# A change to a kernel

A Trainium2 kernel in raw Bass. Each change is traced through the code before it is run; then its result is given, and at the end why.

## The inputs

From the reference program:

~~~python
D_MODEL = 1024
BATCH = 1
SEQ = 512
DEPTH = 2
DEC_BATCH = 8
DEC_SEQ = 1
PAST_LEN = 4096
PAGE_SIZE = 128
CHUNK = 128
A_GROUPS = 4
D_A = D_MODEL // 2
A_GROUP_DIM = D_A // A_GROUPS
D_B = D_MODEL // 2
CONV_B_WIDTH = 3
D_C = D_MODEL // 2
CONV_C_WIDTH = 31
N_BRANCHES = 3
D_BR = D_MODEL // 2
D_IN = 2 * D_A + 3 * D_B + 2 * D_C + N_BRANCHES * D_MODEL
N_KEYS = 128
N_EXPERTS = N_KEYS * N_KEYS
PEER_HEADS = 8
PEER_TOPK = 16
D_KEY = 256
D_KEY_HALF = D_KEY // 2
PEER_BLOCK = 128
EPS = 1e-6
kernel_name = "gated_branch_chunkmlp_shortconv_conformer_peer_decode"
_drawn_inputs = setup_inputs
def setup_inputs(seed: int = 0) -> dict:
    key = jax.random.key(seed)
    ks = jax.random.split(key, 30)
    f32 = jnp.float32
    nrm = lambda k, shape, s: jax.random.normal(k, shape, f32) * s
    return {
        "x_prompt": nrm(ks[0], (BATCH, SEQ, D_MODEL), 1.0),
        "x_sample": nrm(ks[1], (DEC_BATCH, DEC_SEQ, D_MODEL), 1.0),
        "c_prompt": nrm(ks[2], (BATCH, D_MODEL), 1.0),
        "c_sample": nrm(ks[3], (DEC_BATCH, D_MODEL), 1.0),
        "state_conv_b": nrm(ks[4], (DEPTH, DEC_BATCH, CONV_B_WIDTH - 1, D_B), 0.5),
        "state_conv_c": nrm(ks[5], (DEPTH, DEC_BATCH, CONV_C_WIDTH - 1, D_C), 0.5),
        "norm_g": 1.0 + nrm(ks[6], (DEPTH, 2, D_MODEL), 0.1),
        "final_g": 1.0 + nrm(ks[7], (D_MODEL,), 0.1),
        "ada_w": nrm(ks[8], (DEPTH, D_MODEL, 6 * D_MODEL), 0.5 * D_MODEL ** -0.5),
        "ada_b": nrm(ks[9], (DEPTH, 6 * D_MODEL), 0.05),
        "w_in": nrm(ks[10], (DEPTH, D_MODEL, D_IN), D_MODEL ** -0.5),
        "ln_a_g": 1.0 + nrm(ks[11], (DEPTH, D_A), 0.1),
        "ln_a_b": nrm(ks[12], (DEPTH, D_A), 0.1),
        "w_spatial": nrm(ks[13], (DEPTH, A_GROUPS, CHUNK, CHUNK), CHUNK ** -0.5),
        "b_spatial": 1.0 + nrm(ks[14], (DEPTH, A_GROUPS, CHUNK), 0.1),
        "conv_b_w": nrm(ks[15], (DEPTH, CONV_B_WIDTH, D_B), CONV_B_WIDTH ** -0.5),
        "conv_c_w": nrm(ks[16], (DEPTH, CONV_C_WIDTH, D_C), CONV_C_WIDTH ** -0.5),
        "conv_c_b": nrm(ks[17], (DEPTH, D_C), 0.1),
        "ln_c_g": 1.0 + nrm(ks[18], (DEPTH, D_C), 0.1),
        "ln_c_b": nrm(ks[19], (DEPTH, D_C), 0.1),
        "w_branch": nrm(ks[20], (DEPTH, N_BRANCHES, D_BR, D_MODEL), D_BR ** -0.5),
        "w_out": nrm(ks[21], (DEPTH, D_MODEL, D_MODEL), D_MODEL ** -0.5),
        "peer_w_query": nrm(ks[22], (DEPTH, D_MODEL, PEER_HEADS * D_KEY), D_MODEL ** -0.5),
        "peer_sub_keys": nrm(ks[23], (DEPTH, PEER_HEADS, 2, N_KEYS, D_KEY_HALF), D_KEY_HALF ** -0.5),
        "peer_u": nrm(ks[24], (DEPTH, N_EXPERTS, D_MODEL), D_MODEL ** -0.5),
        "peer_v": nrm(ks[25], (DEPTH, N_EXPERTS, D_MODEL), PEER_HEADS ** -0.5),
    }
def setup_inputs(seed=0):
    import zlib
    import numpy as np
    out = dict(_drawn_inputs(seed))
    spreads = {}
    factors = {'b_spatial': 2.833, 'ln_c_g': 2.865, 'ln_c_b': 3.403}
    for name, (base, spread) in spreads.items():
        noise = np.random.default_rng([zlib.crc32(name.encode()), seed]).standard_normal(out[name].shape)
        drawn = base * np.exp(spread * noise) if base else spread * noise
        out[name] = __import__('jax').numpy.asarray(drawn.astype(out[name].dtype))
    for name, factor in factors.items():
        out[name] = (out[name] * factor).astype(out[name].dtype)
    return out
~~~

## The kernel

This version passes the check below. Parts that the changes do not touch are left out, as marked.

~~~python
from contextlib import ExitStack
import concourse.bass as bass
from concourse import mybir
F32 = mybir.dt.float32
F32R = mybir.dt.float32r
U32 = mybir.dt.uint32
ALU = mybir.AluOpType
ACT = mybir.ActivationFunctionType
AX_X = mybir.AxisListType.X
P = 128
D = 1024
KC = D // P
SEQ = 512
NS = 8
T = SEQ + NS
HT = T // 2
H1P = SEQ - HT
NC = 1 + NS
DEPTH = 2
BC = 4
WB, WC = 3, 31
EPS = 1e-6
NMOD = 6 * KC
HEADS, TOPK = 8, 16
HP = 2 * HEADS
NBLK = 128
ND = 392
GT = T - ND
RT_TOK, RT_N = 98, 4
# ... lines 30 to 32 left out
GB = 56
GBN = ND // GB
NSUB = ND // GS
PICKS = HEADS * TOPK
ROWS = 5
NEG = -3.0e38
T_V, T_U, T_B, T_C, T_BB, T_BR, T_O, T_Q, T_EU, T_ED = 0, 4, 8, 16, 24, 28, 64, 72, 88, 216
NT = T_ED + NBLK
RAW_PER_SLOT = NT // 4
# ... lines 42 to 57 stand in the diff
NM = M_ED + NBLK
G_BR, G_O, G_Q, G_EU, G_ED = 24, 72, 80, 96, 224
NG = G_ED // 2
G_FROM = ROUTED * PIECES
G_END = G_FROM + NSUB
# ... lines 63 to 70 left out
assert [k for b in range(NBLK) for k in adds_at(b)] == list(range(PICKS))
# ... lines 72 to 83 left out
        self.eng, self.sem, self.n = eng, sem, 0
# ... lines 85 to 97 left out
UPDATE_ORDER = (4, 5, 6, 7, 0, 1, 2, 3)
def build(nc, stream, x_t, c_t, final_g, ada_params, params, hist_b, hist_c, sub_keys,
          y_out, v_out, hb_p, hb_s, hc_p, hc_s):
    hidden_dram = nc.dram_tensor("hidden_dram", (P, NBLK, ND), F32).ap()
    gate_dram = nc.dram_tensor("gate_dram", (GBN, P, NBLK, GB), F32).ap()
    hid_tok = nc.dram_tensor("hid_tok", (P, NBLK, GT), F32).ap()
    rows_v = stream.rearrange("l n p k m -> (l n p) (k m)")
    hid_elems = hid_tok.rearrange("p j t -> (p j t)").unsqueeze(1)
    stream = stream.rearrange("l n p k m -> (l n) p k m")
    with ExitStack() as ctx:
        def sb(stack, name, shape, dt=F32):
            return stack.enter_context(nc.sbuf_tensor(name, shape, dt))
        def sem(name):
            return ctx.enter_context(nc.semaphore(name))
        raw = sb(ctx, "raw", [P, 4, KC, P])
        w_hi = sb(ctx, "w_hi", [P, 4, KC, P], F32R)
        w_lo = sb(ctx, "w_lo", [P, 4, KC, P], F32R)
        a_hi = sb(ctx, "a_hi", [P, KC * T], F32R)
        a_lo = sb(ctx, "a_lo", [P, KC * T], F32R)
        x = sb(ctx, "x", [P, KC, T])
        par = sb(ctx, "par", [P, NPAR])
        ada_par = sb(ctx, "ada_par", [P, DEPTH, NMOD + 2 * KC])
        ada_row = sb(ctx, "ada_row", [NC, 512])
        cond_silu = sb(ctx, "cond_silu", [P, KC, NC])
        mod = sb(ctx, "mod", [P, NMOD, NC])
        mod_scale = sb(ctx, "mod_scale", [P, 2, KC, NC])
        fin_g = sb(ctx, "fin_g", [P, KC])
        ident = sb(ctx, "ident", [P, P])
# ... lines 126 to 131 stand in the diff
        first = ExitStack()
        cond = sb(first, "cond", [P, KC, NC])
        iota_u = sb(first, "iota_u", [P, P], U32)
        own_row_u = sb(first, "own_row_u", [P, 1], U32)
        first.close()
# ... lines 137 to 158 left out
        ada_raw = sb(trunk, "ada_raw", [P, 2, KC, P])
# ... lines 160 to 177 left out
        acc_tok = sb(peer, "acc_tok", [P, D])
# ... lines 179 to 217 left out
        gate_buf = sb(gs, "gate_buf", [P, NBLK, GB])
# ... lines 219 to 222 left out
        hid_in01 = sb(down, "hid_in01", [P, 2, 4, ND])
        gate_in01 = sb(down, "gate_in01", [P, 2, GBN, 4 * GB])
# ... lines 225 to 229 left out
        third.close()
        peer.close()
        pg = ctx.enter_context(nc.psum_tensor("pg", [P, 2, 2, 512], F32))
        pm = ctx.enter_context(nc.psum_tensor("pm", [P, 4, 512], F32))
        raw_in = [sem(f"raw_in{s}") for s in range(4)]
# ... lines 235 to 240 stand in the diff
        passed = sem("passed")
        silu_ready = sem("silu_ready")
        ada_used, ada_row_ready, ada_prod, mod_taken = (sem(n) for n in ("ada_used", "ada_row_ready", "ada_prod", "mod_taken"))
        sq_ready, sq_used = sem("sq_ready"), sem("sq_used")
        std_ready, nb_ready, hi_of_nb, a_part = (sem(n) for n in ("std_ready", "nb_ready", "hi_of_nb", "a_part"))
# ... lines 246 to 248 left out
        v_prod, v_gelu, v_stats, v_std, v_ready = (sem(n) for n in ("v_prod", "v_gelu", "v_stats", "v_std", "v_ready"))
# ... lines 250 to 261 left out
        x_mid, x_upd, x_smp = sem("x_mid"), sem("x_upd"), sem("x_smp")
# ... lines 263 to 272 left out
        down_done, smp_prod = sem("down_done"), sem("smp_prod")
        down_in = [sem(f"down_in{b}") for b in range(3)]
        gated, ghi_ready, g_ready = sem("gated"), sem("ghi_ready"), sem("g_ready")
        y_fin, y_done = sem("y_fin"), sem("y_done")
        counts_from_one = [mod_taken, lo_ready, *pg_free, s_prod, s_copied, *hid_out, g_out, rt_ready, rt_prod]
        counts_from_two = [g_free, g_prod]
        own_act, own_dve, own_pool = sem("own_act"), sem("own_dve"), sem("own_pool")
# ... lines 280 to 286 left out
        def gated_parts(g):
            if g % 2:
                return tuple(t[:, 0:4 * ND].rearrange("p (j t) -> p j t", j=4) for t in (a_hi, a_lo))
            return h_hi0, h_lo0
        def group_in(g):
            return (hid_in2, gate_in2) if g % 3 == 2 else (hid_in01[:, g % 3], gate_in01[:, g % 3])
        def bank(d):
            return pg[:, d // 2, d % 2] if d < 4 else pm[:, d - 4]
        def samples(t):
# ... lines 296 to 303 stand in the diff
        def _(sp):
            for count in counts_from_one:
                sp.sem_inc(count, 1)
            for count in counts_from_two:
# ... lines 308 to 310 left out
            for b in range(FIRST_BATCHES):
                sp.dma_start(first_tiles[b], stream[4 * b:4 * b + 4].rearrange("n p k m -> p n k m")).then_inc(first_in[b], 16)
# ... lines 313 to 316 left out
            def load(l, r, s):
                sp.dma_start(raw[:, s], stream[bass.ds(l * (NMOD + NT) + r, 1)].rearrange("o p k m -> p (o k) m")
                             ).then_inc(raw_in[s], 16)
            for l in range(DEPTH):
                if l == 0:
                    sp.dma_start(fin_g[:, :], final_g).then_inc(fin_in, 16)
                    sp.wait_ge(ada_used, 4)
                for s in range(4):
                    if l:
                        sp.wait_ge(lo_ready, l * NT + (s - 3) + 1)
                    load(l, NMOD + s, s)
                with sp.Fori(1, (T_EU + 8) // 4) as i:
                    for s in range(4):
                        sp.wait_ge(lo_ready, l * NT + i * 4 + (s - 3) + 1)
                        load(l, i * 4 + (NMOD + s), s)
                with sp.Fori(0, NBLK // 4) as i:
                    for s in range(4):
                        sp.wait_ge(lo_ready, l * NT + i * 4 + (T_EU + 8 + s - 3) + 1)
                        load(l, i * 4 + (NMOD + T_EU + 8 + s), s)
                        sp.wait_ge(hid_ready, l * NBLK + i * 4 + (s + 1))
                        sp.dma_start(hidden_dram[:, bass.ds(i * 4 + s, 1), :].rearrange("p o t -> p (o t)"), hid[:, s, 0:ND]).then_inc(hid_out[s], 16)
                        sp.dma_start(hid_tok[:, bass.ds(i * 4 + s, 1), :].rearrange("p o t -> p (o t)"), hid[:, s, ND:T]).then_inc(hid_out[s], 16)
                with sp.Fori((T_ED + 8) // 4, NT // 4) as i:
                    for s in range(4):
                        sp.wait_ge(lo_ready, l * NT + i * 4 + (s - 3) + 1)
                        load(l, i * 4 + (NMOD + s), s)
# ... lines 343 to 347 left out
        def _(pool):
            own = Steps(pool, own_pool)
            own.do(pool.memset(ident[:, :], 0.0))
            own.do(pool.memset(ones[:, :], 1.0))
            own.do(pool.memset(eps_t[:, :], EPS))
            own.do(pool.memset(base_v[:, :], float((NMOD + T_ED) * P)))
# ... lines 354 to 356 left out
            own.do(pool.affine_select(out=ident[:, :], in_=ident[:, :], compare_op=ALU.not_equal, fill=1.0,
# ... lines 358 to 363 left out
            for l in range(DEPTH):
                if l:
                    pool.wait_ge(x_upd, l * KC)
                    pool.wait_ge(x_smp, l)
                pool.sem_inc(passed, 1)
# ... lines 369 to 374 left out
                if l == 0:
                    pool.wait_ge(ada_used, 4 * FIRST_BATCHES)
# ... lines 377 to 381 left out
                pool.sem_inc(passed, 1)
# ... lines 383 to 388 left out
                pool.sem_inc(passed, 1)
                pool.dma_start(v_out[bass.ds(l, 1)].rearrange("o s d -> (o s) d"), v_tok[P - NS:P, 4, :]).then_inc(early_out, 16)
                pool.wait_ge(cin_ready, l + 1)
                pool.sem_inc(passed, 1)
# ... lines 393 to 396 left out
                pool.sem_inc(passed, 1)
# ... lines 398 to 411 left out
                pool.sem_inc(passed, 1)
                pool.dma_start(keys[:, :, :], sub_keys[bass.ds(l, 1)].rearrange("o p h n -> p (o h) n")).then_inc(keys_in, 16)
                def gather_row(k):
                    pool.wait_ge(row_used, l * PICKS + (k + 1))
                    pool.sem_inc(passed, 1)
# ... lines 417 to 427 left out
                pool.sem_inc(passed, 1)
# ... lines 429 to 433 left out
                for s in range(4):
                    pool.wait_ge(hid_out[s], (l + 1) * (32 * NBLK // 4) + 1)
                pool.sem_inc(passed, 1)
# ... lines 437 to 442 left out
            pool.wait_ge(early_out, DEPTH * 16 * (2 + BC))
            pool.wait_ge(late_out, DEPTH * 16 * (1 + BC))
        @block.scalar
        def _(act):
# ... lines 447 to 451 left out
            def read_product(l, m, g, dst, func, **kw):
                act.wait_ge(prod, l * NM + m)
                for h in range(2):
                    own.do(act.activation(dst(h), pg[:, g % 2, h, 0:HT], func, **kw))
                own.settle()
                act.sem_inc(pg_free[g % 2], 1)
            def square(l, base, n):
                k = n if base else UPDATE_ORDER[n]
                if n >= 2:
                    act.wait_ge(sq_used, l * (2 * KC) + (base * KC + n - 1))
                if l and base == 0:
                    act.wait_ge(x_upd, (l - 1) * KC + n + 1)
                    if n == 0:
                        act.wait_ge(x_smp, l)
                act.activation(sq[:, n % 2, :], x[:, k, :], ACT.Square).then_inc(sq_ready, 1)
            def std(l, base, scale):
# ... lines 468 to 473 stand in the diff
                act.sem_inc(ada_row_ready, 1)
# ... lines 475 to 484 stand in the diff
                    ada_rows(b)
            def modulate(l, w):
                shift = 3 * KC * w
                nth = (l * 2 + w) * (KC + 1)
# ... lines 489 to 497 left out
            act.wait_ge(cond_in, 16)
            act.wait_ge(consts, 1)
            own.link(act.activation(cond_silu[:, :, :], cond[:, :, :], ACT.Silu))
            act.sem_inc(silu_ready, 1)
# ... lines 502 to 509 stand in the diff
                    for n in range(4):
                        square(l, 0, n)
                    ada_rows(2)
                    for n in range(4, KC):
                        square(l, 0, n)
                    split(l, 0, 0)
                    split(l, 0, 1)
                    ada_rows(3)
# ... lines 518 to 529 stand in the diff
                    if t < 4:
                        act.wait_ge(v_prod, l * 4 + (t + 1))
                    else:
                        act.wait_ge(prod, l * NM + 4)
                    own.link(act.activation(v_tok[:, t, :], pm[:, t % 4, :], ACT.Gelu_apprx_tanh))
# ... lines 535 to 538 left out
                own.link(act.activation(v_rstd[:, :], v_mv[:, :, 1], ACT.Sqrt, bias=eps_t[:, 0:1]))
                act.sem_inc(v_std, 1)
                for c in range(BC):
                    ada_before(l, T_U + c)
                    read_product(l, T_U + c + 1, c, lambda h, c=c: ys[:, 1, c, h * HT:(h + 1) * HT], ACT.Gelu_apprx_tanh)
                    split(l, 2, c)
                    ada_after(l, T_U + c)
                act.sem_inc(u_ready, 1)
                for c in range(BC):
# ... lines 548 to 554 left out
                    ada_after(l, n)
# ... lines 556 to 558 left out
                    ada_after(l, n + 1)
                for c in range(BC):
# ... lines 561 to 567 left out
                    if c == 0:
                        act.wait_ge(vt_prod, l + 1)
                        for g in range(BC):
                            own.do(act.copy(vs_t[:, g, :], pm[:, 0, g * P + P - NS:g * P + P]))
# ... lines 572 to 575 left out
                for c in range(BC):
# ... lines 577 to 579 left out
                    ada_after(l, T_BB + c)
# ... lines 581 to 583 left out
                for b in range(3):
                    for step in range(12):
                        n = T_BR + 12 * b + step
# ... lines 587 to 600 left out
                        ada_after(l, n)
# ... lines 602 to 612 left out
                        if b == 1 and step == 10:
                            act.wait_ge(c_sqsum, (l + 1) * BC)
                            for h in range(2):
                                own.do(act.activation(rstd[:, h * HT:(h + 1) * HT], pm[:, 2 + h, 0:HT], ACT.Sqrt,
# ... lines 617 to 623 left out
                                                      bias=p_("ln_c_b")[:, c:c + 1], scale=p_("ln_c_g")[:, c:c + 1]))
                            own.settle()
                            act.sem_inc(src_ready, 1)
                    own.restart()
                for k in range(KC):
# ... lines 629 to 634 stand in the diff
                    split(l, 0, T_O + 4 + k)
                    ada_after(l, T_O + k)
                    act.wait_ge(x_mid, l * KC + (k + 1))
# ... lines 638 to 643 stand in the diff
                    act.wait_ge(s_prod, l * HP + i * 4 + (s + 1) + 1)
                    act.wait_ge(s_used, l * (HP + 2) + i * 4 + (s + 1))
                    b = 2 * (s % 2)
                    own.do(act.copy(score[0:RT_TOK, s % 2, 0:4, :], pm[0:RT_TOK, b, :].rearrange("p (t n) -> p t n", t=4)))
                    own.do(act.copy(score[:, s % 2, 4, :], pm[:, b + 1, 0:P]))
# ... lines 649 to 667 left out
                def load_group(g):
                    hid_to, gate_to = group_in(g)
                    act.sem_inc(passed, 1)
# ... lines 671 to 673 left out
                def take_gates(n):
# ... lines 675 to 678 left out
                    for q in range(2):
                        own.do(act.copy(gate_buf[:, :, t0 + 4 * q:t0 + 4 * q + 4],
                                        pm[:, 2 * (n % 2) + q, :].rearrange("p (t j) -> p j t", t=4)))
                    own.settle()
                    act.sem_inc(g_free, 1)
                    if n % (GB // GS) == GB // GS - 1:
                        act.sem_inc(passed, 1)
                        act.dma_start(gate_dram[n // (GB // GS)].rearrange("p j t -> p (j t)"),
                                      gate_buf[:, :, :].rearrange("p j t -> p (j t)")).then_inc(g_out, 16)
                for block in range(NBLK):
                    s = block % 4
                    act.wait_ge(hid_out[s], (l * (NBLK // 4) + block // 4) * 32 + 1)
# ... lines 691 to 693 left out
                    if block < G_FROM:
# ... lines 695 to 700 left out
                        if k == PIECES - 1 and t:
                            act.wait_ge(rt_prod, l * RT_N + t + 1)
                            own.link(act.copy(rt[:, :, (t - 1) * RT_TOK:t * RT_TOK],
                                              pm[:, 0, 0:3 * RT_TOK].rearrange("p (c t) -> p c t", c=3)))
# ... lines 705 to 710 left out
                    if block == G_END + 4:
                        act.wait_ge(g_out, (l + 1) * (16 * GBN) + 1)
                        for s in range(4):
                            act.wait_ge(hid_out[s], (l * (NBLK // 4) + 2) * 32 + 1)
                        load_group(0)
                        load_group(1)
                    if block == NBLK - 5:
# ... lines 718 to 720 left out
                for block in range(NBLK - 4 if l == DEPTH - 1 else NBLK):
                    act.wait_ge(prod, l * NM + (M_ED + block + 1))
                    split_m(T_ED + 4 + block)
                    if block == 0:
                        for s in range(4):
                            act.wait_ge(hid_out[s], (l + 1) * (32 * NBLK // 4) + 1)
                        load_group(2)
# ... lines 728 to 736 stand in the diff
        @block.vector
        def _(dve):
            own = Steps(dve, own_dve)
            tt = dve.tensor_tensor
            def split(l, m, s):
                dve.wait_ge(hi_ready, l * NT + m + 1)
# ... lines 743 to 755 left out
            def norm(l, w):
# ... lines 757 to 769 left out
                own.link(tt(of_samples, of_samples, mod_scale[:, w, :, 1:NC], ALU.mult))
                own.link(tt(of_samples, of_samples, mod[:, at:at + KC, 1:NC], ALU.add))
# ... lines 772 to 780 left out
            def take_ada(b):
                layer, n = divmod(b, BATCHES)
                dve.wait_ge(ada_prod, b + 1)
                own.link(tt(mod[:, 4 * n:4 * n + 4, :], ada_bank(b)[:, 0:4 * NC].rearrange("p (m c) -> p m c", c=NC),
                            spread(ada_par[:, layer, 4 * n:4 * n + 4], NC, 4), ALU.add))
                dve.sem_inc(mod_taken, 1)
            def ada_taken(l, w):
                for b in batches_at(l, w - 2):
                    take_ada(b)
            def scale_of(l, w):
                at = KC + 3 * KC * w
                own.link(dve.tensor_scalar(mod_scale[:, w], mod[:, at:at + KC, :], 1.0, None, ALU.add))
                own.link(tt(mod_scale[:, w], mod_scale[:, w], spread(ada_par[:, l, NMOD + w * KC:NMOD + (w + 1) * KC], NC, KC), ALU.mult))
            dve.wait_ge(consts, 1)
            dve.wait_ge(ada_par_in, 16)
            for l in range(DEPTH):
                if l == 0:
                    for b in range(FIRST_BATCHES - 1):
                        take_ada(b)
                    split(l, 0, 0)
                    split(l, 1, 1)
                    take_ada(FIRST_BATCHES - 1)
                    scale_of(l, 0)
                    dve.wait_ge(x_in, 16)
# ... lines 805 to 810 stand in the diff
                    own.link(dve.bn_stats(v_stat[:, t, :], v_tok[:, t, :]))
                    own.link(dve.bn_aggr(v_mv[:, t, :], v_stat[:, t, :]))
                dve.sem_inc(v_stats, 1)
                dve.wait_ge(par_in, (l + 1) * (16 * (1 + 2 * BC)))
# ... lines 815 to 818 left out
                for c in range(BC):
                    ada_taken(l, T_U + c)
# ... lines 821 to 829 left out
                def times_factor(l, n, c, wide, narrow, w, count):
# ... lines 831 to 833 left out
                    own.do(tt(wide[:, c, w - 1:w - 1 + HT], pg[:, g, 0, 0:HT], fac[:, c % 2, 0:HT], ALU.mult))
                    own.do(tt(wide[:, c, w - 1 + HT:w - 1 + SEQ], pg[:, g, 1, 0:H1P], fac[:, c % 2, HT:SEQ], ALU.mult))
                    own.do(tt(narrow[:, c, :, w - 1], pg[:, g, 1, H1P:HT], fac[:, c % 2, SEQ:T], ALU.mult))
# ... lines 837 to 839 left out
                for c in range(BC):
# ... lines 841 to 843 left out
                    ada_taken(l, n)
                    ada_taken(l, n + 1)
# ... lines 846 to 860 left out
                def mix(l, g, first):
                    dve.wait_ge(mix_prod, l * BC + (first + 1))
                    own.link(tt(mix_t[:, :].rearrange("p (c t) -> p c t", c=4), pm[:, g, :].rearrange("p (c t) -> p c t", c=4),
# ... lines 864 to 898 left out
                for c in range(BC):
                    take(l, T_BB + c + 1)
                    ada_taken(l, T_BB + c)
                    for h in range(2):
                        s_ = slice(h * HT, (h + 1) * HT)
                        own.do(tt(ys[:, 0, c, s_], pg[:, c % 2, h, 0:HT], ys[:, 0, c, s_], ALU.mult))
# ... lines 905 to 909 left out
                def centre_c():
                    dve.wait_ge(c_sum, l + 1)
                    for h in range(2):
                        own.do(dve.tensor_scalar(mean[:, h * HT:(h + 1) * HT], pm[:, h, 0:HT], 1.0 / 512, None, ALU.mult))
# ... lines 914 to 926 left out
                for b in range(3):
                    for step in range(12):
                        n = T_BR + 12 * b + step
                        if not (step < 4 or 6 <= step < 10):
                            q = (step - 4) if step < 6 else step - 8
                            for d in (2 * q, 2 * q + 1):
# ... lines 933 to 935 left out
                                for h in range(2):
                                    s_ = slice(h * HT, (h + 1) * HT)
                                    own.do(tt(merged[:, d, s_] if b == 0 else sig[:, d % 4, s_], pg[:, m % 2, h, 0:HT],
# ... lines 939 to 946 left out
                        ada_taken(l, n)
# ... lines 948 to 969 left out
                for k in range(KC):
                    gate = mod[:, 2 * KC + k, :]
                    take(l, M_O + k + 1)
                    own.do(tt(tmp8[:, :], pg[:, k % 2, 1, H1P:HT], gate[:, 1:NC], ALU.mult))
                    for h, a, b_, ta, tb in PARTS:
                        own.do(dve.scalar_tensor_tensor(out=x[:, k, ta:tb], in0=pg[:, k % 2, h, a:b_], scalar=gate[:, 0:1],
                                                        in1=x[:, k, ta:tb], op0=ALU.mult, op1=ALU.add))
                    own.settle()
                    own.link(tt(x[:, k, SEQ:T], x[:, k, SEQ:T], tmp8[:, :], ALU.add))
                    release(k)
# ... lines 980 to 990 stand in the diff
                    dve.sem_inc(passed, 1)
                    tiles = [(t, slice(0, RT_TOK if t < RT_N else P)) for t in range(ROUTED)]
                    for t, r in tiles:
                        own.do(dve.max(pick_v[r, s, t, 0:8], score[r, s % 2, t, :]))
# ... lines 995 to 1020 left out
                dve.sem_inc(passed, 1)
                def route_piece(t, k):
# ... lines 1023 to 1064 left out
                    if k == 11:
# ... lines 1066 to 1072 left out
                        else:
                            own.link(dve.scalar_tensor_tensor(out=at_f[:, :], in0=picked[:, 0, :], scalar=float(NBLK), in1=picked[:, 1, :],
# ... lines 1075 to 1094 left out
                def gated_lo(g):
# ... lines 1096 to 1098 left out
                    dve.sem_inc(g_ready, 1)
                def add_row(k):
                    v = rows[:, k % ROWS, :]
                    dve.wait_ge(row_in[k % ROWS], row_turns(l, k) * 16)
                    if k == 0:
                        dve.tensor_scalar(acc_tok[:, :], v, coef[:, 0:1], None, ALU.mult).then_inc(row_used, 1)
                    else:
                        dve.wait_ge(row_used, l * PICKS + k + ROWS)
                        dve.scalar_tensor_tensor(out=acc_tok[:, :], in0=v, scalar=coef[:, k:k + 1], in1=acc_tok[:, :],
# ... lines 1108 to 1112 left out
                for block in range(NBLK):
# ... lines 1114 to 1118 left out
                    if block == G_FROM - 1:
# ... lines 1120 to 1122 left out
                        dve.sem_inc(passed, 1)
                        one_hots(0)
                    if block == NBLK - 5:
                        gate_times_hidden(0)
                    if block == NBLK - 2:
# ... lines 1128 to 1130 left out
                for block in range(NBLK):
                    g, j = divmod(block, 4)
                    if block + 4 < NBLK:
# ... lines 1134 to 1144 left out
                if l + 1 < DEPTH:
                    split(l + 1, 0, 0)
                    split(l + 1, 1, 1)
                    own.do(dve.tensor_scalar(base_v[:, :], base_v[:, :], float((NMOD + NT) * P), None, ALU.add))
                for n, d in enumerate(UPDATE_ORDER):
                    dve.wait_ge(down_done, l * KC + n + 1)
                    dve.scalar_tensor_tensor(out=x[:, d, 0:SEQ], in0=bank(d)[:, 0:SEQ], scalar=mod[:, 5 * KC + d, 0:1],
                                             in1=x[:, d, 0:SEQ], op0=ALU.mult, op1=ALU.add).then_inc(x_upd, 1)
                    if n == 1:
                        dve.wait_ge(smp_prod, l + 1)
                        own.link(tt(tmp64[:, :, :], pm[:, 0, 0:KC * 32].rearrange("p (d t) -> p d t", d=KC)[:, :, 32 - NS:32],
                                    mod[:, 5 * KC:6 * KC, 1:NC], ALU.mult))
# ... lines 1157 to 1160 left out
            root(2 * DEPTH)
# ... lines 1162 to 1165 left out
        def _(pe):
            def both(outs, w, a, first, last):
# ... lines 1168 to 1170 left out
                for h in range(2):
                    mm = pe.matmul(outs[h], w[1], a[h][0], start=False, stop=last)
                return mm
            def weights(l, m):
                pe.wait_ge(lo_ready, l * NT + m + 1 + 1)
# ... lines 1176 to 1179 left out
            def product(parity, s, rhs, ks=range(KC)):
                outs = [pg[:, parity, h, 0:HT] for h in range(2)]
                for n, k in enumerate(ks):
                    mm = both(outs, (w_hi[:, s, k, :], w_lo[:, s, k, :]), [rhs(n, h) for h in range(2)], n == 0, n == len(ks) - 1)
                mm.then_inc(prod, 1)
            def square_sum(l, base, k):
                pe.wait_ge(sq_ready, l * (2 * KC) + (base * KC + k + 1))
                for h in range(2):
                    mm = pe.matmul(pm[:, h, 0:HT], ones[:, :], sq[:, k % 2, h * HT:(h + 1) * HT], start=k == 0, stop=k == KC - 1)
                mm.then_inc(sq_used, 1)
            def first_ada(b):
                pe.wait_ge(first_in[b], 16)
                if b >= 2:
                    pe.wait_ge(mod_taken, b)
                for k in range(KC):
                    mm = pe.matmul(ada_bank(b)[0:NC, :], cond_silu[:, k, :], first_tiles[b][:, :, k, :], start=k == 0, stop=k == KC - 1)
# ... lines 1196 to 1206 stand in the diff
                pe.wait_ge(ada_row_ready, b + 1)
                pe.sem_inc(passed, 1)
                for s in range(4):
                    mm = pe.transpose(ada_bank(b)[:, s * NC:(s + 1) * NC], ada_row[:, s * P:(s + 1) * P], ident[0:NC, 0:NC])
                mm.then_inc(ada_prod, 1)
            def ada_step(l, w):
                for b in batches_at(l, w - 1):
                    ada_turn(b)
                for g in tiles_at(l, w):
                    ada_tile(g)
            pe.wait_ge(consts, 1)
            pe.wait_ge(silu_ready, 1)
            for l in range(DEPTH):
                if l == 0:
                    for b in range(FIRST_BATCHES):
                        first_ada(b)
                        ada_turn(b)
                        if b in (1, 2):
                            for n in range(4 * b - 4, 4 * b):
                                square_sum(l, 0, n)
                else:
                    pe.wait_ge(x_upd, (l - 1) * KC + 2)
# ... lines 1229 to 1234 stand in the diff
                    hi, lo = w_hi[:, :, k, :], w_lo[:, :, k, :]
                    out = pm[:, t % 4, :]
                    pe.matmul(out, a_hi[:, tok], hi, start=k == 0, stop=False)
                    pe.matmul(out, a_hi[:, tok], lo, start=False, stop=False)
                    return pe.matmul(out, a_lo[:, tok], hi, start=False, stop=k == KC - 1)
                weights(l, 3)
                pe.wait_ge(std_ready, l * 4 + 2)
                for k in range(KC):
                    pe.wait_ge(a_part, l * (2 * KC) + k + 1)
                    for t in range(4):
# ... lines 1245 to 1259 stand in the diff
                pe.wait_ge(v_ready, l + 1)
                pe.wait_ge(mask_done, l + 1)
                pe.wait_ge(mod_taken, l * BATCHES + (FIRST_BATCHES + 3) + 1)
                for g in range(BC):
                    mm = pe.transpose(pm[:, 0, g * P:(g + 1) * P], v_tok[:, 4, g * P:(g + 1) * P], ident[:, :])
                mm.then_inc(vt_prod, 1)
                for g in (1, 2, 3):
                    for c in range(4):
                        mm = pe.matmul(pm[:, g, c * P:(c + 1) * P], v_tok[:, c, g * P:(g + 1) * P],
                                       p_("w_s")[:, g * P:(g + 1) * P], start=True, stop=True)
                    mm.then_inc(mix_prod, 1)
# ... lines 1271 to 1276 left out
                for c in range(4):
                    mm = pe.matmul(pm[:, 0, c * P:(c + 1) * P], v_tok[:, c, 0:P], p_("w_s")[:, 0:P], start=True, stop=True)
                mm.then_inc(mix_prod, 1)
                pe.wait_ge(glu_ready, l + 1)
                for s in range(4):
# ... lines 1282 to 1284 left out
                    ada_step(l, T_BB + s)
                for b in range(3):
                    for step in range(12):
                        s = step % 4
                        weights(l, T_BR + 12 * b + step)
# ... lines 1290 to 1306 left out
                        ada_step(l, T_BR + 12 * b + step)
                        if b == 1 and step == 6:
                            pe.wait_ge(conv_ready, l + 1)
                            for c in range(BC):
                                for h in range(2):
                                    mm = pe.matmul(pm[:, h, 0:HT], ones[:, :], ys[:, 2, c, h * HT:(h + 1) * HT], start=c == 0, stop=c == BC - 1)
                            mm.then_inc(c_sum, 1)
                        if b == 1 and step == 9:
                            pe.wait_ge(mod_taken, (l + 1) * BATCHES + 1)
                            for c in range(BC):
                                pe.wait_ge(c_sq, l * BC + (c + 1))
                                for h in range(2):
                                    mm = pe.matmul(pm[:, 2 + h, 0:HT], ones[:, :], sq[:, c % 2, h * HT:(h + 1) * HT], start=c == 0, stop=c == BC - 1)
                                mm.then_inc(c_sqsum, 1)
                pe.wait_ge(merged_split, l + 1)
                for k in range(KC):
                    weights(l, T_O + k)
                    buffer(l, G_O // 2 + k // 2, k % 2)
                    product(k % 2, k % 4, chunk)
# ... lines 1326 to 1333 stand in the diff
                    pe.wait_ge(s_copied, l * HP + i * 4 + (s - 1 if s >= 1 else 0) + 1)
                    k = keys[:, bass.ds(i * 4 + s, 1), :].rearrange("p o n -> p (o n)")
                    b = 2 * (s % 2)
                    for t in range(RT_N):
                        pe.matmul(pm[0:RT_TOK, b, t * P:(t + 1) * P], q_t[:, s % 2, t * RT_TOK:(t + 1) * RT_TOK], k, start=True, stop=True)
                    pe.matmul(pm[:, b + 1, 0:P], q_t[:, s % 2, ND:T], k, start=True, stop=True).then_inc(s_prod, 1)
# ... lines 1340 to 1342 left out
                for k in range(KC):
                    pe.wait_ge(a_part, l * (2 * KC) + KC + k + 1)
                    for s in range(2):
                        mm = both([pg[:, s, h, 0:HT] for h in range(2)], (w_hi[:, s, k, :], w_lo[:, s, k, :]),
# ... lines 1347 to 1355 stand in the diff
                    product(s % 2, s, chunk)
                    scores(l, 0, s - 1)
                scores(l, 0, 3)
                with pe.Fori(1, HP // 4) as i:
                    for s in range(4):
# ... lines 1361 to 1363 left out
                        if s:
                            scores(l, i, s - 1)
                    scores(l, i, 3)
# ... lines 1367 to 1370 left out
                def gates(l, i, n):
# ... lines 1372 to 1374 left out
                    for t in range(GS):
                        for z in range(2):
                            mm = pe.matmul(pm[:, 2 * (n % 2) + t // 4, (t % 4) * P:(t % 4 + 1) * P], one_i[:, n % 2, t, :],
                                           one_j[:, n % 2, z, t, :], start=z == 0, stop=z == 1)
                    mm.then_inc(g_prod, 1)
# ... lines 1380 to 1382 left out
                with pe.Fori(0, RT_N) as i:
# ... lines 1384 to 1387 left out
                    for c in range(3):
                        mm = pe.transpose(pm[:, 0, c * RT_TOK:(c + 1) * RT_TOK], picked[0:RT_TOK, c, :], ident[0:RT_TOK, 0:RT_TOK])
                    mm.then_inc(rt_prod, 1)
                pe.wait_ge(rt_ready, (l + 1) * RT_N + 1)
                pe.sem_inc(passed, 1)
# ... lines 1393 to 1397 left out
                    up(l, 0, G_FROM + n)
                    gates(l, 0, n)
                for k in range(G_END, -(-G_END // 4) * 4):
                    up(l, 0, k)
# ... lines 1402 to 1407 stand in the diff
                        pe.wait_ge(g_ready, l * 32 + i * 2 + (b + 1))
                    hi, lo = gated_parts(b)
# ... lines 1410 to 1415 stand in the diff
                        mm = pe.matmul(out, w_lo[:, j, d, :], hi[:, j, :], start=False, stop=last)
                        if last:
                            turned_n = SEQ - ND
                            pe.transpose(bank(d)[:, ND:SEQ], acc_tok[0:turned_n, d * P:(d + 1) * P], ident[0:turned_n, 0:turned_n]
                                         ).then_inc(down_done, 1)
                    mm.then_inc(prod, 1)
# ... lines 1422 to 1424 left out
                pe.sem_inc(passed, 1)
# ... lines 1426 to 1428 left out
                with pe.Fori(1, 15) as i:
                    for b in range(2):
                        for j in range(4):
                            down_block(l, i, j, b)
# ... lines 1433 to 1442 stand in the diff
                square_sum(DEPTH, 0, n)
def _lay_out(i, np):
    L = DEPTH
    def tiles(w):
# ... lines 1447 to 1452 left out
    stream = np.empty((L, NMOD + NT, P, KC, P), np.float32)
    params = np.empty((L, P, NPAR), np.float32)
    for l in range(L):
        s = stream[l]
        s[0:NMOD] = tiles(i["ada_w"][l])
        t = s[NMOD:]
        w_in = tiles(i["w_in"][l])
        u, v, hb, bb, cb, ac, gc = (w_in[4 * n:4 * n + 4] for n in range(7))
        t[T_V:T_V + 4], t[T_U:T_U + 4] = v, u
        t[T_B:T_C:2], t[T_B + 1:T_C:2] = hb, cb
        t[T_C:T_BB:2], t[T_C + 1:T_BB:2] = gc, ac
        t[T_BB:T_BR] = bb
        for b, r in enumerate((1, 0, 2)):
            n = T_BR + 12 * b
# ... lines 1467 to 1469 left out
        t[T_O:T_Q] = tiles(i["w_out"][l])
        t[T_Q:T_EU] = tiles(i["peer_w_query"][l])
        t[T_EU:T_ED] = i["peer_u"][l].reshape(P, NBLK, KC, P).transpose(1, 3, 2, 0)
        t[T_ED:NT] = i["peer_v"][l].reshape(P, NBLK, KC, P).transpose(1, 0, 2, 3)
# ... lines 1474 to 1489 left out
    return {
        "stream": stream, "x_t": channels(tokens), "c_t": channels(cond), "final_g": channels(i["final_g"]),
# ... lines 1492 to 1496 left out
_OUTS = {
    "y_out": (P, KC, T), "v_out": (DEPTH, NS, 512), "hb_p": (DEPTH, P, BC, WB - 1), "hb_s": (DEPTH, P, BC, NS, WB - 1),
    "hc_p": (DEPTH, P, BC, WC - 1), "hc_s": (DEPTH, P, BC, NS, WC - 1),
}
def kernel(**inputs):
# ... lines 1502 to 1514 left out
    return (np.ascontiguousarray(y[:SEQ]).reshape(1, SEQ, D), np.ascontiguousarray(y[SEQ:]).reshape(NS, 1, D),
            np.asarray(r["v_out"]).reshape(DEPTH, NS, 1, 512), rows(r["hb_p"])[:, None], rows(r["hb_s"]),
            rows(r["hc_p"])[:, None], rows(r["hc_s"]))
~~~

## The check

Each version is built for the chip and then run in the instruction-level simulator with its race detector on. The run must end, and the outputs must be finite and agree with the reference within bounds. A version can fail by a data race, a semaphore race, a deadlock, NaN or inf, wrong values, a read of memory that it has not written, or a refusal by the build. The simulator fills memory that was never written with NaN and refuses most reads of bytes that still belong to an earlier tile.

## Change 1, to the kernel above

~~~diff
--- before.py
+++ after.py
@@ -42,16 +42,23 @@
 BATCHES = NMOD // 4
 FIRST_BATCHES = 2 * KC // 4
 OWN_STEPS = (3, 3, 4, 5, *range(6, 14), *range(T_BB, T_BR), *range(T_BR, T_BR + 16))
-NEXT_STEPS = tuple(range(T_BR + 24, T_O + 4))
+GAP_1, GAP_2 = T_V + 2, T_O + KC
+NEXT_STEPS = (*range(T_BR + 24, T_O + 2), GAP_2, GAP_2)
 TILE_STEP = {4 * FIRST_BATCHES + n: (0, w) for n, w in enumerate(OWN_STEPS)}
 for _l in range(1, DEPTH):
     TILE_STEP |= {4 * BATCHES * _l + n: (_l - 1, w) for n, w in enumerate(NEXT_STEPS)}
-    TILE_STEP |= {4 * BATCHES * _l + len(NEXT_STEPS) + n: (_l, w) for n, w in enumerate(OWN_STEPS)}
+    TILE_STEP |= {4 * BATCHES * _l + len(NEXT_STEPS) + n: (_l, w) for n, w in enumerate((GAP_1,) * 4 + OWN_STEPS[4:])}
 assert len(OWN_STEPS) + len(NEXT_STEPS) == NMOD and sorted(TILE_STEP) == list(range(4 * FIRST_BATCHES, NMOD * DEPTH))
+RAW_TILES = [g for g in sorted(TILE_STEP) if TILE_STEP[g][1] != GAP_1]
 def tiles_at(l, w):
     return [g for g in TILE_STEP if TILE_STEP[g] == (l, w)]
+def before(g):
+    n = RAW_TILES.index(g)
+    return RAW_TILES[n - 2] if n >= 2 else None
 def loads_at(l, w):
-    return [g for g in TILE_STEP if TILE_STEP[g][0] == l and TILE_STEP.get(g - 2) == (l, w - 1)]
+    return [g for g in RAW_TILES if TILE_STEP[g][0] == l and TILE_STEP.get(before(g)) == (l, w - 1)]
+def loads_first(l):
+    return [g for g in RAW_TILES if TILE_STEP[g][0] == l and (before(g) is None or TILE_STEP[before(g)][0] < l)]
 def batches_at(l, w):
     return [g // 4 for g in tiles_at(l, w) if g % 4 == 3]
 M_BR, M_O, M_Q, M_EU, M_ED = 28, 76, 84, 100, 228
@@ -126,6 +133,7 @@
         ones = sb(ctx, "ones", [P, P])
         iota_f = sb(ctx, "iota_f", [P, P])
         eps_t = sb(ctx, "eps_t", [P, 1])
+        root_of_one = sb(ctx, "root_of_one", [P, 1])
         own_row = sb(ctx, "own_row", [P, 1])
         base_v = sb(ctx, "base_v", [P, 1])
         tmp8 = sb(ctx, "tmp8", [P, NS])
@@ -235,6 +243,7 @@
         cond_in, x_in, fin_in, ada_par_in = sem("cond_in"), sem("x_in"), sem("fin_in"), sem("ada_par_in")
         first_in = [sem(f"first_in{b}") for b in range(FIRST_BATCHES)]
         ada_in = [sem("ada_in0"), sem("ada_in1")]
+        gap_in = sem("gap_in")
         par_in = sem("par_in")
         keys_in = sem("keys_in")
         consts = sem("consts")
@@ -296,8 +305,12 @@
             return t[:, :].rearrange("p (k t) -> p k t", k=KC)[:, :, SEQ:T]
         first_tiles = [raw[:, :, :, :], *(t[:, 0:4 * KC * P].rearrange("p (s k m) -> p s k m", s=4, k=KC) for t in (
             merged[:, :, :].rearrange("p k t -> p (k t)"), ys[:, :, :, :].rearrange("p b c t -> p (b c t)"))), last_first[:, :, :, :]]
+        gap_tiles = [t[:, 0:KC * P].rearrange("p (k m) -> p k m", k=KC) for z in range(2) for t in (
+            hid_in01[:, z].rearrange("p j t -> p (j t)"), gate_in01[:, z].rearrange("p b x -> p (b x)"))]
+        def in_gap(g):
+            return TILE_STEP.get(g, (0, 0))[1] == GAP_1
         def ada_bank(b):
-            return pm[:, 2 + b % 2]
+            return pg[:, 1, 0] if in_gap(4 * b) else pm[:, 2 + b % 2]
         PARTS = ((0, 0, HT, 0, HT), (1, 0, H1P, HT, SEQ))
         block = ctx.enter_context(nc.Block())
         @block.sync
@@ -468,6 +481,8 @@
                 act.wait_ge(sq_used, l * (2 * KC) + (base + 1) * KC)
                 for h in range(2):
                     act.activation(rstd[:, h * HT:(h + 1) * HT], pm[:, h, 0:HT], ACT.Sqrt, bias=eps_t[:, 0:1], scale=scale).then_inc(std_ready, 1)
+            def prepare_roots():
+                act.activation(root_of_one[:, 0:1], ones[:, 0:1], ACT.Sqrt)
             def ada_rows(b):
                 act.wait_ge(ada_used, 4 * (b + 1))
                 own.link(act.copy(ada_row[:, :], ada_bank(b)[0:NC, :]))
@@ -475,10 +490,14 @@
             def load_ada(g):
                 layer, n = divmod(g, NMOD)
                 act.sem_inc(passed, 1)
-                act.dma_start(ada_raw[:, g % 2], stream[layer * (NMOD + NT) + n]).then_inc(ada_in[g % 2], 16)
+                z = RAW_TILES.index(g) % 2
+                act.dma_start(ada_raw[:, z], stream[layer * (NMOD + NT) + n]).then_inc(ada_in[z], 16)
+            def load_gap(l, n):
+                act.sem_inc(passed, 1)
+                act.dma_start(gap_tiles[n], stream[l * (NMOD + NT) + 4 * FIRST_BATCHES + n]).then_inc(gap_in, 16)
             def ada_before(l, w):
                 for g in loads_at(l, w):
-                    act.wait_ge(ada_used, g - 1)
+                    act.wait_ge(ada_used, before(g) + 1)
                     load_ada(g)
             def ada_after(l, w):
                 for b in batches_at(l, w):
@@ -502,8 +521,8 @@
             own.restart()
             for l in range(DEPTH):
                 if l == 0:
-                    load_ada(4 * FIRST_BATCHES)
-                    load_ada(4 * FIRST_BATCHES + 1)
+                    for g in loads_first(0):
+                        load_ada(g)
                     ada_rows(0)
                     ada_rows(1)
                     act.wait_ge(x_in, 16)
@@ -518,12 +537,15 @@
                     split(l, 0, 2)
                     split(l, 0, 3)
                 else:
+                    prepare_roots()
                     for n in range(KC):
                         square(l, 0, n)
-                    load_ada(l * NMOD + 4 * FIRST_BATCHES)
-                    load_ada(l * NMOD + 4 * FIRST_BATCHES + 1)
                 std(l, 0, 1.0 / D)
+                if l:
+                    for g in loads_first(l):
+                        load_ada(g)
                 modulate(l, 0)
+                ada_after(l, GAP_1)
                 own.restart()
                 act.wait_ge(trunk_init, l + 1)
                 for t in range(5):
@@ -629,6 +651,7 @@
                     act.wait_ge(merged_ready, l * KC + (k + 1))
                     own.link(act.copy(a_hi[:, k * T:(k + 1) * T], merged[:, k, :]))
                     act.sem_inc(mhi_ready, 1)
+                prepare_roots()
                 for k in range(KC):
                     ada_before(l, T_O + k)
                     act.wait_ge(prod, l * NM + (M_O + k + 1))
@@ -638,6 +661,7 @@
                     square(l, 1, k)
                 std(l, 1, 1.0 / D)
                 modulate(l, 1)
+                ada_after(l, GAP_2)
                 own.restart()
                 act.wait_ge(keys_in, (l + 1) * 16)
                 def take_scores(l, i, s):
@@ -728,9 +752,14 @@
                     if block % 4 == 0 and block // 4 + 3 < NBLK // 4:
                         act.wait_ge(g_ready, l * 32 + (block // 4 + 1))
                         load_group(block // 4 + 3)
+                    if l + 1 < DEPTH and block in (NBLK - 8, NBLK - 4):
+                        act.wait_ge(g_ready, l * 32 + (block // 4 + 1))
+                        for n in range(2):
+                            load_gap(l + 1, 2 * (block == NBLK - 4) + n)
                     if block % 4 == 1 and block // 4 + 1 < NBLK // 4:
                         gated_hi(block // 4 + 1)
                 own.restart()
+            prepare_roots()
             for n in range(KC):
                 square(DEPTH, 0, n)
             std(DEPTH, 0, 1.0 / D)
@@ -805,6 +834,7 @@
                 split(l, 2, 2)
                 split(l, 3, 3)
                 norm(l, 0)
+                ada_taken(l, GAP_1 + 2)
                 own.restart()
                 for t in range(5):
                     dve.wait_ge(v_gelu, l * 5 + (t + 1))
@@ -980,11 +1010,12 @@
                     dve.sem_inc(x_mid, 1)
                     split(l, T_O + 4 + k, k % 4)
                     ada_taken(l, T_O + k)
-                    if k == KC - 2 and l + 1 < DEPTH:
-                        scale_of(l + 1, 0)
                 own.restart()
                 scale_of(l, 1)
                 norm(l, 1)
+                ada_taken(l, GAP_2 + 2)
+                if l + 1 < DEPTH:
+                    scale_of(l + 1, 0)
                 own.restart()
                 def tops_of(l, i, s):
                     dve.wait_ge(s_copied, l * HP + i * 4 + (s + 1) + 1)
@@ -1196,11 +1227,17 @@
                 mm.then_inc(ada_used, 4)
             def ada_tile(g):
                 b, s = divmod(g, 4)
-                pe.wait_ge(ada_in[g % 2], (g // 2 - 2 * FIRST_BATCHES + 1) * 16)
+                if in_gap(g):
+                    pe.wait_ge(gap_in, g // NMOD * 64)
+                    tile = gap_tiles[s]
+                else:
+                    z, turns = RAW_TILES.index(g) % 2, RAW_TILES.index(g) // 2
+                    pe.wait_ge(ada_in[z], (turns + 1) * 16)
+                    tile = ada_raw[:, z]
                 if s == 0:
                     pe.wait_ge(mod_taken, b)
                 for k in range(KC):
-                    mm = pe.matmul(ada_bank(b)[0:NC, s * P:(s + 1) * P], cond_silu[:, k, :], ada_raw[:, g % 2, k, :],
+                    mm = pe.matmul(ada_bank(b)[0:NC, s * P:(s + 1) * P], cond_silu[:, k, :], tile[:, k, :],
                                    start=k == 0, stop=k == KC - 1)
                 mm.then_inc(ada_used, 1)
             def ada_turn(b):
@@ -1229,6 +1266,7 @@
                     pe.wait_ge(x_smp, l)
                     for n in range(KC):
                         square_sum(l, 0, n)
+                    ada_step(l, GAP_1)
                 def v_parts(t, k):
                     t0 = t * P if t < 4 else T - P
                     tok = slice(k * T + t0, k * T + t0 + P)
@@ -1245,15 +1283,19 @@
                         mm = v_parts(t, k)
                         if k == KC - 1:
                             mm.then_inc(v_prod, 1)
+                ada_step(l, GAP_1 + 1)
                 pe.wait_ge(v_gelu, l * 5 + 1)
                 for k in range(KC):
                     mm = v_parts(4, k)
                 mm.then_inc(prod, 4)
                 pe.wait_ge(v_gelu, l * 5 + 4)
                 pe.sem_inc(passed, 1)
-                ada_step(l, 3)
+                if l == 0:
+                    ada_step(l, T_V + 3)
                 for w in range(T_U, T_C):
                     weights(l, w)
+                    if w == T_U + 1:
+                        pe.wait_ge(mod_taken, l * BATCHES + FIRST_BATCHES + (2 if l else 1))
                     buffer(l, w // 2 - 2, w % 2)
                     product(w % 2, w % 4, chunk)
                     ada_step(l, w)
@@ -1326,8 +1368,13 @@
                     ada_step(l, T_O + k)
                     if k >= 2:
                         square_sum(l, 1, k - 2)
-                for k in range(KC - 2, KC):
-                    square_sum(l, 1, k)
+                square_sum(l, 1, KC - 2)
+                gap = tiles_at(l, GAP_2)
+                for g in gap[0:1]:
+                    ada_tile(g)
+                square_sum(l, 1, KC - 1)
+                for g in gap[1:]:
+                    ada_tile(g)
                 def scores(l, i, s):
                     pe.wait_ge(keys_in, (l + 1) * 16)
                     pe.wait_ge(q_ready, l * HP + i * 4 + (s + 1))
@@ -1347,9 +1394,10 @@
                                   [chunk(k, h) for h in range(2)], k == 0, k == KC - 1)
                         if k == KC - 1:
                             mm.then_inc(prod, 1)
+                ada_step(l, GAP_2 + 1)
+                scores(l, 0, 0)
                 if l + 1 < DEPTH:
                     pe.wait_ge(mod_taken, (l + 1) * BATCHES + FIRST_BATCHES + 1)
-                scores(l, 0, 0)
                 for s in range(2, 4):
                     weights(l, T_Q + s)
                     buffer(l, G_Q // 2 + 1, s % 2)
@@ -1402,6 +1450,11 @@
                 with pe.Fori(-(-G_END // 4), NBLK // 4) as i:
                     for k in range(4):
                         up(l, i, k)
+                def turn_samples(l):
+                    pe.wait_ge(x_upd, l * KC + 1)
+                    for d in range(KC):
+                        mm = pe.transpose(pm[:, 0, d * 32:(d + 1) * 32], acc_tok[P - 32:P, d * P:(d + 1) * P], ident[P - 32:P, P - 32:P])
+                    mm.then_inc(smp_prod, 1)
                 def down_block(l, i, j, b, first=False, last=False):
                     weights(l, i * 8 + (T_ED + 4 * b + j))
                     if j == 0:
@@ -1410,6 +1463,8 @@
                     if last:
                         pe.wait_ge(row_used, (l + 1) * PICKS + ROWS)
                     for d in UPDATE_ORDER:
+                        if last and d == UPDATE_ORDER[4]:
+                            turn_samples(l)
                         out = bank(d)[:, 0:ND]
                         pe.matmul(out, w_hi[:, j, d, :], hi[:, j, :], start=first, stop=False)
                         pe.matmul(out, w_hi[:, j, d, :], lo[:, j, :], start=False, stop=False)
@@ -1433,10 +1488,6 @@
                 for b in range(2):
                     for j in range(4):
                         down_block(l, 15, j, b, last=b == 1 and j == 3)
-                pe.wait_ge(x_upd, l * KC + 1)
-                for d in range(KC):
-                    mm = pe.transpose(pm[:, 0, d * 32:(d + 1) * 32], acc_tok[P - 32:P, d * P:(d + 1) * P], ident[P - 32:P, P - 32:P])
-                mm.then_inc(smp_prod, 1)
             pe.wait_ge(x_upd, (DEPTH - 1) * KC + 2)
             pe.wait_ge(x_smp, DEPTH)
             for n in range(KC):
~~~

### Trace

1. Hunks, in order.
 - Constants: `GAP_1`, `GAP_2`, new `NEXT_STEPS`, layer 1's `TILE_STEP`, `RAW_TILES`, `before`, `loads_at`, `loads_first`.
 - SBUF `root_of_one` [P,1]; semaphore `gap_in`.
 - `gap_tiles` over `hid_in01`/`gate_in01`; `in_gap`; `ada_bank` may be `pg[:, 1, 0]`.
 - ACT: `prepare_roots`; `load_ada` slots by `RAW_TILES` index; `load_gap`; `ada_before` uses `before(g)+1`; first loads of layer 1 move after `std`; `ada_after(l, GAP_1)` and `ada_after(l, GAP_2)`; gap loads at blocks 120 and 124.
 - DVE: `ada_taken(l, GAP_1 + 2)`, `ada_taken(l, GAP_2 + 2)`; `scale_of(l + 1, 0)` moves.
 - PE: `ada_tile` picks gap or raw; `ada_step(l, GAP_1)`; `ada_step(l, GAP_1 + 1)` after the v products; old `ada_step(l, 3)` becomes `if l == 0: ada_step(l, T_V + 3)`; a `mod_taken` wait at `w == T_U + 1`; gap 2 tiles among the square sums; `ada_step(l, GAP_2 + 1)`; `turn_samples` moves inside the last down block.

2. The numbers. NMOD = 48, BATCHES = 12, FIRST_BATCHES = 4. GAP_1 = 0+2 = 2 and GAP_2 = 64+8 = 72. NEXT_STEPS is 52..65 (14 entries) plus 72, 72, so 16. OWN_STEPS has 4+8+4+16 = 32. The sum is 48 and the assert holds. Tiles 16..47 sit at layer 0 own steps, with 16 and 17 at (0,3), 18 at (0,4), 19 at (0,5). Tiles 48..61 are at (0,52..65), 62 and 63 at (0,72), 64..67 at (1,2), 68..95 at (1,6) onward.

3. Raw slots. `RAW_TILES` is 16..63 then 68..95, so 68 has index 48, slot 0, and `before(68)` = 62; 69 has index 49, slot 1, before 63. Do the unguarded loads of 68 and 69 overwrite tiles still read? ACT has passed `ada_rows(15)` in `ada_after(0, GAP_2)`, which waits `ada_used` ≥ 64, the increment of tile 63. For 62, `before` is 60 at step 64, so it loads at (0,65), inside the `T_O + k` loop. The turns also count right: index 48 gives `(24 + 1) * 16`. The slot scheme is sound if each tile runs exactly once.

4. Gap loads. At block 120 ACT waits `g_ready` ≥ 31, so group 30 is finished. Group 30 has 30 % 3 = 0 and lives in `[:, 0]`; `gap_tiles[0]` and `[1]` are those buffers. At block 124 the wait is 32, group 31, 31 % 3 = 1, tiles 2 and 3. Each view takes 1024 of 4*392 = 1568 or 7*224 = 1568 elements. Source row `l*(NMOD+NT)+16+n` is tile 64+n. PE waits `gap_in` ≥ 64//48*64 = 64, all four loads. What aliases these buffers in layer 1 is in left-out lines; not decided here.

5. Bank `pg[:, 1, 0]` is down bank 2. DVE's update of d = 2 is the seventh in `UPDATE_ORDER`. PE reaches `ada_step(1, GAP_1)` only after the square sum of n = 7, whose ACT square followed `x_upd` of all eight updates. Bank 2 has been read by then.

6. Now each call of `ada_step` on PE. In layer 0, `ada_step(l, GAP_1 + 1)` is `ada_step(0, 3)`. It is unconditional in the loop over `l`. Does `tiles_at(0, 3)` come out empty? No: by step 2 it is [16, 17]. A few lines below, `if l == 0: ada_step(l, T_V + 3)` is `ada_step(0, 3)` again. So both tiles run twice in layer 0, and the first run stands directly after the four v products.

7. What does the early run write? `ada_tile(16)` has b = 4, s = 0. `in_gap(16)` is false because its step is 3, so `ada_bank(4)` is `pm[:, 2]`. It writes `pm[0:9, 2, 0:128]` with `start` true at k = 0, and tile 17 writes columns 128:256. The v product for t = 2 has just been put into `pm[:, 2, :]` by `v_parts`, whose output is `pm[:, t % 4, :]`.

8. Who reads that bank, and is there a wait? ACT runs `own.link(act.activation(v_tok[:, t, :], pm[:, t % 4, :], ACT.Gelu_apprx_tanh))` after `v_prod` reaches its count. For t = 2 that read needs `v_prod` to reach t+1 = 3, and cannot begin before the t = 2 product is done. PE's early tile waits only on `ada_in[0]` ≥ 16 (a load issued at the start) and `mod_taken` ≥ 4. `mod_taken` starts at 1 and the first four `take_ada` calls precede `norm`, so it is already met. The waits `v_gelu, l * 5 + 1` and `v_gelu, l * 5 + 4` both stand after the call. The old `ada_step(l, 3)` stood behind the second one. Nothing orders PE's write against ACT's read. The Trainium skill's PSUM page says that a TensorE write and a ScalarE read in one bank and quadrant at once are a collision; partitions 0..8 are in quadrant 0 for both.

9. Value consequence. If the matmul wins, channels 0:256 of tokens 256..264 become ada sums before Gelu. The duplicate also adds 2 to `ada_used`: after tiles 16, 17, 16, 17 it is 20, where tiles 18 and 19 have not run. ACT's `ada_before` for a load waiting on tile 18 then needs 19 and passes early, so `ada_raw` can be overwritten before PE reads it; `ada_rows(4)` waits 20 and can copy an incomplete row from bank 2.

10. DVE has the same numbering collision in layer 1. `ada_taken(1, GAP_1 + 2)` is w = 4 and takes `batches_at(1, 2)` = [16]; later `ada_taken(1, T_U + 0)` is w = 4 too and takes batch 16 again. Its `ada_prod` wait is already met, so it reads `pg[:, 1, 0]` a second time and adds an extra `mod_taken`. Later PE guards on `mod_taken` then open one early. This is met after layer 0's fault.

11. Remaining places. `turn_samples` waits `x_upd` ≥ l*8+1, the update of d = 4, bank `pm[:, 0]`, whose final matmul and `down_done` were issued before d = 0, so it can be met and bank 0 has been read. `prepare_roots` writes `root_of_one` from `ones`, after `consts`. `scale_of(1, 0)` follows `take_ada(15)`; batches 12 to 15 are then taken. None of these comes before step 8.

12. Weighing. No wait blocks ahead of the v products and the operands are of forms used elsewhere, so a build refusal or an early hang is unlikely. The unordered write of `pm[:, 2]` against the Gelu read in layer 0 exists on every schedule and comes first; the wrong values and early semaphores of steps 9 and 10 follow it. The forecast is a data race.

Verdict before the run: it fails with a data race (chance of passing: 4 in 100).

### Result

The version failed with a data race.

~~~text
PsumBankConflict: PSUM bank conflict (core 0): Activation READ(pm) and the earlier PE WRITE(pm) both use PSUM bank 6, partitions 0-31, and nothing orders them: the earlier instruction is PE instruction #168 and engine Activation is only synchronized with PE instructions through #157.
Prior Instruction I-16209 :  PE Matmult out=[dt.float32@pm_set+1024:[[2048, 9], [1, 128]]] in=[dt.float32@ada_raw_set+896:[[2048, 128], [1, 128]], dt.float32@cond_silu_set+63:[[72, 128], [1, 9]]] start_tensor_calc=False stop_tensor_calc=True tile_size=(128, 32) tile_position=(0, 0)  update:S[ada_used]++1
Current Instruction I-3402 : ACT Activation wait:S[v_prod]>=3 out=[dt.float32@v_tok_set+1024:[[2560, 128], [1, 512]]] in=[dt.float32@pm_set+1024:[[2048, 128], [1, 512]], 0, 1, 0] func=ActivationFunctionType.Gelu_apprx_tanh  update:S[own_act]++1
~~~

## Trying a fix

Steps 6 to 8 found it: I-16209 is the early layer 0 ada tile writing `pm[:, 2]`, PSUM bank 6; I-3402 is the t = 2 Gelu behind `v_prod` 3. The early call must serve only layer 1. Step 10's second taking of batch 16 is mended too.

~~~diff
--- before.py
+++ after.py
@@ -848,5 +848,6 @@
                 own.link(dve.reciprocal(v_rstd[:, :], v_rstd[:, :]))
                 for c in range(BC):
-                    ada_taken(l, T_U + c)
+                    if c:
+                        ada_taken(l, T_U + c)
                     for t in ((0, 1), (2, 3), (4,), ())[c]:
                         own.do(dve.tensor_scalar(v_tok[:, t, :], v_tok[:, t, :], v_mv[:, t, 0:1], v_rstd[:, t:t + 1],
@@ -1284,5 +1285,6 @@
                         if k == KC - 1:
                             mm.then_inc(v_prod, 1)
-                ada_step(l, GAP_1 + 1)
+                if l:
+                    ada_step(l, GAP_1 + 1)
                 pe.wait_ge(v_gelu, l * 5 + 1)
                 for k in range(KC):
~~~

Layer 0 now runs tiles 16 and 17 once, behind the `v_gelu` waits, and layer 1 still turns batch 16 after its v products. DVE takes batch 16 once, so `mod_taken` reaches 18 exactly when `pg[:, 1, 0]` is free for the product at `T_U + 1`. The skipped call is empty in layer 0. The remaining risk is a layer 1 alias of the gap buffers in left-out lines, or another fault hidden so far. Chance of passing: 83 in 100.

The patched version failed with a data race.

~~~text
RaceCondition: Single-core race (core 0)
WRITE(ada_raw) without proper synchronization with prior op READ(gate_in01) which is PE instruction #14833, but this WRITE is only synchronized with PE instructions through #14824. The current op is SDMA packets on HWDGE queue of Activation (qActDynamicHW) engines 0,1,2,3,4,5,6,7,8,9,10,11,12,13,14,15 (#123 on engine 0).
Prior Instruction I-22903 :  PE Matmult wait:S[gap_in]>=64 out=[dt.float32@pg_set+1152:[[2048, 9], [1, 128]]] in=[dt.float32@gate_in01_set:[[3136, 128], [1, 128]], dt.float32@cond_silu_set:[[72, 128], [1, 9]]] start_tensor_calc=True stop_tensor_calc=False tile_size=(128, 32) tile_position=(0, 0) 
[cut]
~~~

### A second try, on top of the first

The first fault is gone; one it hid now shows. The flagged write to `ada_raw` is a DMA on the Activation queue. I-22903 writes `pg_set+1152`, 1024 + 128, so it opens gap tile 65 from `gap_tiles[1]` in `gate_in01`; the message shows that `ada_raw` shares those bytes. PE #14833 less the eight matmuls of tile 64 leaves #14824, the last square sum, which `std` awaited through `sq_used`. So the loads of tiles 68 and 69 right after `std` outrun the gap reads. Step 3 checked only tiles 62 and 63. The change placed these loads there. They need `ada_used` at 68, the count after tile 67, which `ada_rows(16)` awaits in `ada_after(l, GAP_1)`. Moving them behind that call leaves the gap work beside the norm. The message is cut.

~~~diff
--- before.py
+++ after.py
@@ -542,9 +542,9 @@
                         square(l, 0, n)
                 std(l, 0, 1.0 / D)
+                modulate(l, 0)
+                ada_after(l, GAP_1)
                 if l:
                     for g in loads_first(l):
                         load_ada(g)
-                modulate(l, 0)
-                ada_after(l, GAP_1)
                 own.restart()
                 act.wait_ge(trunk_init, l + 1)
~~~

Both loads are now issued after ACT has seen `ada_used` reach 68, so all four gap tiles have been read. Tile 68 is needed only at step 6, and the gap tiles wait for neither load, so no cycle arises. `before(70)` still places the next load at step 7. The risk left is that another buffer written early in layer 1, by Pool or DVE in left-out lines, shares the gap bytes. Chance of passing: 77 in 100.

The patched version passed the check.

The pass bears out both orderings: tiles 16 and 17 run once behind the `v_gelu` waits, and tiles 68 and 69 load after the gap reads. It cures both faults, though not run on a chip. In the second message tile 64's eight matmuls are #14825 to #14832, between the last square sum, #14824, and the read at #14833. The message shows only that `ada_raw` shares bytes of `gap_tiles[1]`. Whether it also reaches the other gap tiles rests on left-out lines, so the count of 68 is shown to be enough, not to be the least that would do. The `if c:` guard was not tested alone. The patch gives up the overlap of those two loads with `modulate(1, 0)`; the gap tiles and their place stay. No printed line shows another place to mend.

## Why change 1 failed

The rule that decides the first fault is on the PSUM page of the Trainium skill: a TensorE write and a ScalarE read must not meet in one bank and quadrant. On a chip an overlap raises an error and mostly gives wrong read data. Before the change, the call for step 3 stood behind `pe.wait_ge(v_gelu, l * 5 + 4)`.

The second fault has another rule: a DMA into shared bytes must be ordered after the last read of those bytes through any buffer, not only of the slot it refills. Before the change no ada tile was read from `hid_in01` or `gate_in01`, and layer 1's first loads stood behind its squares, which wait for `x_upd`.

The trace in hindsight. The forecast was right. Step 6 decided it, by evaluating `ada_step(l, GAP_1 + 1)` at l = 0; steps 7 and 8 give the bank, the readers and the missing wait.

Step 9's extra `ada_used` recounts correctly: 16 from the first four batches plus 4 gives 20, just what `ada_rows(4)` awaits. No run shows its effect.

Step 10's second fault is real in the code: `ada_taken(1, 4)` runs twice and takes batch 16 twice. No run failed on it, and the patched version lacks it.

Step 3 called the slot scheme sound if each tile runs exactly once. The second run shows that this is not enough, because `ada_raw` shares bytes with `gate_in01`. Step 4 left the aliasing of the gap buffers open, and there the hidden fault lay. The patched version keeps those buffers.

To carry over. When a change adds a step number to a table that is looked up by offset (`w`, `w - 1`, `w - 2`), evaluate every new call in each layer and compare it with the numbers already used, because an unconditional call may pick up another layer's work ahead of the wait that guarded it. When it also lends a buffer to new data, check every later load against the last read of all the bytes it may share.
